# A change to a kernel

A Trainium2 kernel in raw Bass. Each change is traced through the code before it is run; then its result is given, and at the end why.

## The inputs

From the reference program:

~~~python
D_MODEL = 1024
BATCH = 1
SEQ = 1024
DEPTH = 1
DEC_BATCH = 8
DEC_SEQ = 8
PAST_LEN = 1024
PAGE_SIZE = 128
D_MIX = D_MODEL
HEAD_DIM = 64
H_GLA = (3 * D_MIX) // (8 * HEAD_DIM)
GLA_DK = HEAD_DIM // 2
GLA_DV = HEAD_DIM
GLA_LR = 16
GLA_GATE_NORM = 16.0
GLA_CHUNK = 64
GLA_W = H_GLA * GLA_DV
POOL_WIDTH = D_MIX // 4
POOL_WINDOWS = (2, 4, 8, 16)
POOL_GROUP = POOL_WIDTH // 4
POOL_HIST = 16 - 1
H_FOX = (3 * D_MIX) // (8 * HEAD_DIM)
FOX_W = H_FOX * HEAD_DIM
Q_BLOCK = 128
N_META = 16
EPS = 1e-6
SPLIT_SIZES = (H_GLA * GLA_DK, H_GLA * GLA_DK, GLA_W, GLA_LR, GLA_W,
               POOL_WIDTH, POOL_WIDTH,
               FOX_W, FOX_W, FOX_W, H_FOX, FOX_W)
D_IN = sum(SPLIT_SIZES)
SPLIT_IDX = tuple(sum(SPLIT_SIZES[:i + 1]) for i in range(len(SPLIT_SIZES) - 1))
kernel_name = "hymba_gla_pool_fox_step"
_drawn_inputs = setup_inputs
def setup_inputs(seed: int = 0) -> dict:
    key = jax.random.key(seed)
    ks = jax.random.split(key, 24)
    n_pages = PAST_LEN // PAGE_SIZE
    n_used = DEC_BATCH * n_pages
    n_phys = (n_used * 5) // 4
    nrm = jax.random.normal
    page_table = jax.random.permutation(ks[0], n_phys)[:n_used].reshape(DEC_BATCH, n_pages).astype(jnp.int32)
    fox_bias_base = jnp.linspace(1.0, 4.0, H_FOX)[None, :]
    return {
        "x_prompt": nrm(ks[1], (BATCH, SEQ, D_MODEL), jnp.float32),
        "x_sample": nrm(ks[2], (DEC_BATCH, DEC_SEQ, D_MODEL), jnp.float32),
        "cache_fox_k": nrm(ks[3], (DEPTH, n_phys, PAGE_SIZE, H_FOX, HEAD_DIM), jnp.float32),
        "cache_fox_v": nrm(ks[4], (DEPTH, n_phys, PAGE_SIZE, H_FOX, HEAD_DIM), jnp.float32),
        "cache_fox_logf": jax.nn.log_sigmoid(2.0 + 0.5 * nrm(ks[5], (DEPTH, n_phys, PAGE_SIZE, H_FOX), jnp.float32)),
        "state_gla": 0.5 * nrm(ks[6], (DEPTH, DEC_BATCH, H_GLA, GLA_DK, GLA_DV), jnp.float32),
        "state_pool": nrm(ks[7], (DEPTH, DEC_BATCH, POOL_HIST, POOL_WIDTH), jnp.float32),
        "page_table": page_table,
        "meta_tokens": nrm(ks[8], (N_META, D_MODEL), jnp.float32),
        "norm_pre": 1.0 + 0.05 * nrm(ks[9], (DEPTH, D_MODEL), jnp.float32),
        "norm_post": 1.0 + 0.05 * nrm(ks[10], (DEPTH, D_MODEL), jnp.float32),
        "w_in": nrm(ks[11], (DEPTH, D_MODEL, D_IN), jnp.float32) * D_MODEL ** -0.5,
        "gla_w_up": nrm(ks[12], (DEPTH, GLA_LR, H_GLA * GLA_DK), jnp.float32) * GLA_LR ** -0.5,
        "gla_b_gate": 0.1 * nrm(ks[13], (DEPTH, H_GLA * GLA_DK), jnp.float32),
        "gla_norm": 1.0 + 0.05 * nrm(ks[14], (DEPTH, GLA_DV), jnp.float32),
        "pool_w": nrm(ks[15], (DEPTH, 4, POOL_GROUP, POOL_GROUP), jnp.float32) * POOL_GROUP ** -0.5,
        "pool_scale": 1.0 + 0.1 * nrm(ks[16], (DEPTH, POOL_WIDTH), jnp.float32),
        "fox_b_f": fox_bias_base + 0.3 * nrm(ks[17], (DEPTH, H_FOX), jnp.float32),
        "w_out": nrm(ks[18], (DEPTH, D_MIX, D_MODEL), jnp.float32) * D_MIX ** -0.5,
    }
def setup_inputs(seed=0):
    import zlib
    import numpy as np
    out = dict(_drawn_inputs(seed))
    spreads = {}
    factors = {'cache_fox_logf': 3.956}
    for name, (base, spread) in spreads.items():
        noise = np.random.default_rng([zlib.crc32(name.encode()), seed]).standard_normal(out[name].shape)
        drawn = base * np.exp(spread * noise) if base else spread * noise
        out[name] = __import__('jax').numpy.asarray(drawn.astype(out[name].dtype))
    for name, factor in factors.items():
        out[name] = (out[name] * factor).astype(out[name].dtype)
    return out
~~~

## The kernel

This version passes the check below. Parts that the changes do not touch are left out, as marked.

~~~python
from contextlib import ExitStack
import concourse.bass as bass
from concourse import mybir
F32 = mybir.dt.float32
F32R = mybir.dt.float32r
BF16 = mybir.dt.bfloat16
I32 = mybir.dt.int32
ALU = mybir.AluOpType
ACT = mybir.ActivationFunctionType
AX = mybir.AxisListType
P = 128
D = 1024
# ... lines 13 to 17 left out
NT = LP + NS
TH = NT // 3
NTILE = SEQ // P
H, HD = 6, 64
DK, DV = 32, 64
LR = 16
PAGE, NPAGE = 128, 8
PAST = PAGE * NPAGE
HIST = 15
CH = 64
NCH = SEQ // CH
EPS = 1e-6
GATE = 1.0 / 16.0
NEG = -1e30
SLOT = 384
W_GQ, W_GK, W_GV, W_LR, W_GG = 0, 192, 384, 768, 784
W_PV, W_PG, W_FQ, W_FK, W_FV, W_FF, W_FG = 1168, 1424, 1680, 2064, 2448, 2832, 2838
CHUNKS = [[(W_LR, 0, LR), (W_FF, LR, H)]]
CHUNKS += [[(W_GV + P * i, 0, P)] for i in range(3)]
CHUNKS += [[(W_PV + P * i, 0, P)] for i in range(2)]
CHUNKS += [[(W_GK, 0, P)], [(W_GQ, 0, P)], [(W_GQ + P, 0, 64), (W_GK + P, 64, 64)]]
CHUNKS += [[(W_FK + P * i, 0, P)] for i in range(3)]
CHUNKS += [[(W_FQ + P * i, 0, P)] for i in range(2)]
CHUNKS += [[(W_FV + P * i, 0, P)] for i in range(3)]
CHUNKS += [[(W_GG + P * i, 0, P)] for i in range(3)]
CHUNKS += [[(W_PG + P * i, 0, P)] for i in range(2)]
CHUNKS += [[(W_FG + P * i, 0, P)] for i in range(3)]
CHUNKS += [[(W_FQ + 2 * P, 0, P)]]
C_LF, C_GV, C_PV, C_GKA, C_GQA, C_QKB = 0, 1, 4, 6, 7, 8
C_FK, C_FV, C_GG, C_PG, C_FG = 9, 14, 17, 20, 22
NCHUNK = len(CHUNKS)
C_FQ = [12, 13, NCHUNK - 1]
GATES = list(range(C_GG, C_FG + 3))
GBLOCKS = [(NMETA + P * j, P) for j in range(NTILE)] + [(LP, NS), (0, NMETA)]
PIECES = [(NMETA, SLOT), (NMETA + SLOT, SLOT), (NMETA + 2 * SLOT, NT - NMETA - 2 * SLOT)]
def side_jobs():
    s = {c: [] for c in range(NCHUNK)}
    s[1] = [("gate", g, t) for g in range(2) for t in range(3)]
    s[6] = []
    s[4] = [("v_rows", b) for b in range(10)] + [("hist",), ("pool_last", 0), ("logf_rows",), ("page_prefix",)]
    s[5] = [("pool_last", 1)] + [("pool", 0, i) for i in range(3)]
    s[6] += [("pool", 1, i) for i in range(3)]
    s[8] = [("kd_rows", i) for i in range(5)] + [("state", 0)]
    gla = [("sample_q",)]
    for j in range(NTILE):
        if j:
            gla += [("out", j - 1)]
        gla += [("scores", j), ("state", 2 * j + 1), ("state", 2 * j + 2)]
    gla += [("sample_scores",), ("out", 7), ("sample_out",), ("sample_state", 0), ("sample_state", 1)]
    for c in range(4):
        s[9 + c] = gla[(0, 10, 20, 28)[c]:(10, 20, 28, len(gla))[c]]
    s[13] = [("meansq", i, q) for i in range(3) for q in range(3)]
    s[14] = [("k_rows", t) for t in range(9)]
    s[16] = [("fv_rows", t) for t in range(10)]
    return s
# ... lines 73 to 79 stand in the diff
def p1_chunks(j):
    m = NMETA + P * (j + 1)
    n = -(-m // 512)
    edges = [(m * i // n + 15) // 16 * 16 for i in range(n)] + [m]
    return list(zip(edges[:-1], edges[1:]))
QUARTER = 256
QUARTERS = [(p, q) for p in range(3) for q in range(4)]
P1_UNITS = [(j, c) for j in range(NTILE) for c in range(len(p1_chunks(j)))]
def score_width(j):
    return NMETA + P * (j + 1)
def turn_units(p, q):
    return [(p, q, s) for s in range(q + 2)]
SAMPLE_THIRDS = [(0, 344), (344, 688), (688, 1024)]
def sample_keys(b):
    return [("R", ("page_kT", b, i, p)) for i in range(2) for p in range(3)]
def sample_turns(b):
    return [("R", ("s_probsT", b, 0)), ("R", ("s_probsT", b, 1))]
def sample_products(b):
    items = [("R", ("s_attend", b - 1))] if b else []
    items += [("L", (b + 1, i)) for i in range(3)] if 1 <= b < NB - 1 else []
    return items + ([("R", ("s_scores", b, i)) for i in range(3)] if b < NB else [])
def plan():
    order = []
    def scored(p, q):
        return [(p, j, c) for j, c in P1_UNITS if j // 2 == q]
    def score(p, j, c):
        if c + 1 < len(p1_chunks(j)):
            return [("S", ("P1", p, j, c))], []
        return [("S", ("P1", p, j, c)), ("N", (p, j))], [("M", (p, j))]
    late = []
    for u in scored(0, 0):
        items, exps = score(*u)
        order += items
        late += exps
    order += late + sample_keys(0)[:3]
    late = []
    for u in scored(0, 1):
        items, exps = score(*u)
        order += items
        late += exps
    order += sample_keys(0)[3:]
    behind = []
    for n_q, (p, q) in enumerate(QUARTERS):
        if n_q:
            order += late
            late = []
        if 2 <= n_q <= NB + 2:
            order += sample_products(n_q - 2)
        if behind:
            order += [("V", unit) for unit in behind] + [("R", ("sum",) + behind[0][:2])]
# ... lines 130 to 138 left out
        after = 2 if q == 3 else 0
# ... lines 140 to 190 left out
def build(nc, a, o):
    with ExitStack() as ctx:
        def sb(name, shape, dt=F32):
            return ctx.enter_context(nc.sbuf_tensor(name, shape, dt))
        def sem(name):
            return ctx.enter_context(nc.semaphore(name))
        def stage(*tensors):
            with ExitStack() as s:
                return [s.enter_context(nc.sbuf_tensor(n, d, t)) for n, d, t in tensors]
        _, wol_a = stage(("pad_y", [P, 8 * NT], F32), ("wol_a", [P, 6, D], F32R))
# ... lines 201 to 205 left out
        ident = sb("ident", [P, P])
# ... lines 207 to 242 left out
        PS = ctx.enter_context(nc.psum_tensor("PS", [P, 8, 512], F32))
# ... lines 244 to 247 left out
        _, kpage, pagesB, kT, sprob, q_diag, sprobT0, rows_even, nf_b, PT, rows_odd = stage(
# ... lines 249 to 253 left out
        _, yh0, yl0, yh1, yl1, xres, zout, woh, wol_b, gpost = stage(
# ... lines 255 to 258 left out
        _, wuh, wul, _, low_h, low_l = stage(
            ("pad_c", [P, 2 * NT], F32), ("wuh", [P, GW], F32R), ("wul", [P, GW], F32R),
            ("pad_d", [P, 2 * NT - 2 * GW], F32), ("low_h", [P, NT], F32R), ("low_l", [P, NT], F32R))
        wo_raw_a, _, wo_raw_b = stage(("wo_raw_a", [P, 6, D], F32), ("pad_b", [P, 6 * NT + 8 * D], F32),
# ... lines 263 to 299 left out
        rstd, refine = RA[:, 4 * D:4 * D + 9], RA[:, 4 * D + 9:4 * D + 18]
# ... lines 301 to 320 left out
        sq_done, sqv_done, rms_done, xs_done = sem("sq_done"), sem("sqv_done"), sem("rms_done"), sem("xs_done")
        wg_half, whi_half = sem("wg_half"), sem("whi_half")
        refined, xs_pool, gpre_full, gpre_done = sem("refined"), sem("xs_pool"), sem("gpre_full"), sem("gpre_done")
# ... lines 324 to 364 left out
        def bank(key):
            return PS[:, place(key)[0], :]
# ... lines 367 to 378 left out
        def drained(eng, key):
            _, free, before = place(key)
# ... lines 381 to 383 left out
        def chunk_psum(c):
            return PS[:, 3 * (c % 2):3 * (c % 2) + 3, 0:TH]
# ... lines 386 to 389 left out
        def s_slot(user):
            n = slot_of(user)
            return PS[:, 2 * n:2 * n + 2, :].rearrange("p b t -> p (b t)")
        def s_head(user, i):
            return PS[:, 2 * slot_of(user) + i, :]
# ... lines 395 to 397 left out
        def s_taken(pe, user):
# ... lines 399 to 401 left out
            if last[0] == "P1":
                pe.wait_ge(p1_done, P1S.index(last) + 1)
# ... lines 404 to 444 left out
        def o_quarter():
            return PS[:, 4, 0:QUARTER]
# ... lines 447 to 449 left out
        XORDER = [NTILE] + list(range(NTILE))
        def x_halves(i):
            t = XORDER[i]
            for half in range(2):
                ks = slice(4 * half, 4 * half + 4)
                src = PS[:, (6, 1)[i % 2] + half, :].rearrange("p (k t) -> p k t", t=P)
# ... lines 456 to 459 left out
        def x_scaled(eng, i):
            if i in SCALED_POOL:
                eng.wait_ge(xs_pool, SCALED_POOL.index(i) + 1)
            else:
                eng.wait_ge(xs_done, SCALED_DVE.index(i) + 1)
# ... lines 465 to 475 left out
        def first_out(t):
            n_, col = ((3, 0), (4, 0), (4, 2 * P), (5, 0))[t]
            return PS[:, n_, col:col + FIRST_COLS[t].stop - FIRST_COLS[t].start]
        def low_out(t, rows=64):
            return PS[0:rows, (0, 5, 0, 1)[t], 0:FIRST_COLS[t].stop - FIRST_COLS[t].start]
# ... lines 481 to 494 left out
        def _(sp):
# ... lines 496 to 510 left out
            for i, t in enumerate(XORDER):
# ... lines 512 to 635 left out
                    s_ready(sp, ("T", 2, 2, 3))
                elif k == 7:
                    sp.wait_ge(p1_done, len(P1S))
                sp.dma_start(wo_raw[k], wo_src[k]).then_inc(d_wo[k], 16)
            sp.dma_start(gpost[:, :], a["norm_post"][0:1, :].to_broadcast([P, D])).then_inc(d_post, 16)
            for n, t in enumerate(PROJ):
                m = P if t < NTILE else NS
                rows = slice(P * t, P * t + P)
                x, y = ((a["x_prompt"][0, rows], o["y_p"][0, rows]) if t < NTILE else
                        (a["x_sample"].rearrange("b t n -> (b t) n"), o["y_s"].rearrange("b t n -> (b t) n")))
                if n:
                    sp.wait_ge(y_done, 2 * n)
                sp.dma_start(xres[0:m, :], x).then_inc(d_xres, 16)
                for half in range(2):
                    cols = slice(D // 2 * half, D // 2 * half + D // 2)
                    sp.wait_ge(y_done, 2 * n + half + 1)
                    sp.dma_start(y[:, cols], zout[0:m, cols]).then_inc(d_y, 16)
            sp.wait_ge(d_y, 32 * len(PROJ))
            sp.wait_ge(d_k_out, 16 * 10)
            sp.wait_ge(d_state_out, 16 * NB)
            sp.wait_ge(d_pool_out, 16 * (NB + 1))
            sp.wait_ge(d_out, 16 * (3 + 1 + 2 + 10))
        @block.gpsimd
        def _(pool):
            g = pool
            n = [0]
            def link(ins):
                n[0] += 1
                ins.then_inc(pool_step, 1)
                g.wait_ge(pool_step, n[0])
            link(g.memset(wr[:, 0, :, LR + H:32], 0.0))
            g.memset(eps[:, :], EPS).then_inc(wz, 1)
            g.memset(w_up, 0.0).then_inc(wup_zero, 1)
            def keep(ap, pattern, base, mult, fill=0.0, op=ALU.is_ge, last=False):
                ins = g.affine_select(out=ap, in_=ap, compare_op=op, fill=fill, base=base, pattern=pattern,
                                      channel_multiplier=mult)
                if last:
                    ins.then_inc(consts_set, 1)
                else:
                    link(ins)
            g.dma_start(pidx[:, :], a["page_table"].rearrange("b (g a) -> (b g) a", a=1)).then_inc(d_idx, 16)
            g.dma_start(ptab[:, :], a["page_table"].rearrange("(a b) g -> a (b g)", a=1)).then_inc(d_ptab, 16)
            link(g.memset(one[:, :], 1.0))
            for m in (ident, identb):
                link(g.memset(m[:, :], 0.0))
                keep(m[:, :], [[-1, P]], 0, 1, 1.0, ALU.not_equal, last=m is identb)
            g.wait_ge(d_idx, 16)
            g.indirect_dma_start(QK[0:NS, 3, 0:PAGE * H], None,
                                 a["cache_fox_logf"][0].rearrange("g p h -> g (p h)"),
                                 bass.IndirectOffsetOnAxis(ap=pidx[:, 0:1], axis=0)).then_inc(d_lf, 16)
            w_scale(g, 1)
# ... lines 687 to 693 stand in the diff
            link(g.memset(E[64:P, 5, :], 0.0))
            for i in range(4):
                r = slice(64 * (i % 2), 64 * (i % 2) + 64)
                g.dma_start(pool_w[r, i // 2, r], a["pool_w"][0, i]).then_inc(d_poolw, 16)
            g.wait_ge(xt_full, 2 * 9)
            w_low(g, 2)
            link(g.memset(reset, 1.0))
            link(g.memset(reset[:, 0:1], 0.0))
            link(g.memset(reset[:, NMETA:LP].rearrange("p (c t) -> p c t", t=CH)[:, :, 0:1], 0.0))
            link(g.memset(reset[:, LP:NT].rearrange("p (c t) -> p c t", t=TS)[:, :, 0:1], 0.0))
            g.memset(ones_row, 1.0).then_inc(consts_set, 1)
            link(g.memset(page_before[:, :], 1.0))
            pb = page_before[:, :].rearrange("p (b g) -> p b g", g=NPAGE)
            keep(pb, [[-NPAGE, NB], [0, NPAGE]], 0, 1)
            keep(pb, [[NPAGE, NB], [1, NPAGE]], -1, -1)
            link(g.memset(head_of[:, :], 1.0))
            keep(head_of[:, :], [[-DK, 4]], 0, 1)
            keep(head_of[:, :], [[DK, 4]], DK - 1, -1)
            link(g.memset(causal[:, :], 1.0))
            keep(causal[:, :], [[1, CH]], CH, -1)
            keep(causal[0:CH, :], [[1, CH]], 0, -1, last=True)
            link(g.memset(causal_s[:, :], 1.0))
            cs = causal_s[:, :].rearrange("p (b t) -> p b t", t=TS)
            keep(cs, [[TS, NB], [1, TS]], 0, -1)
            keep(cs, [[-TS, NB], [0, TS]], 0, 1)
            link(g.memset(same_seq[:, :], 1.0))
            keep(same_seq[:, :], [[-TS, NB]], 0, 1)
            keep(same_seq[:, :], [[TS, NB]], TS - 1, -1)
            link(g.memset(block_mean[:, :], 0.0))
            for r in (slice(0, 64), slice(64, P)):
                link(g.memset(block_mean[r, r], 1.0 / DV))
            g.memset(pmax[:, :, :, :], -3e38).then_inc(pmax_low, 1)
            link(g.memset(mask_neg[:, :], 0.0))
            keep(mask_neg[:, :], [[-1, P]], 0, 1, NEG)
            link(g.memset(mask_new[:, :], 0.0))
            keep(mask_new[:, :], [[-1, TS]], 0, 1, NEG)
            link(g.memset(pick_q[:, :], 0.0))
            pq = pick_q[:, :].rearrange("p (h i q) -> p h i q", i=4, q=TS)[:, :, 0:2, :]
            keep(pq, [[0, 3], [0, 2], [1, TS]], 0, -1, 1.0, ALU.not_equal, last=True)
            v_cache = a["cache_fox_v"][0].rearrange("g p h d -> g p (h d)")
            def load_values(b, i):
                u = b % 2
                if b >= 2 and i == 0:
                    drained(g, ("s_attend", b - 2))
                for page in range(3 * i, min(3 * i + 3, NPAGE)):
                    g.dma_start(v_pages[u][:, page, :], cache_page(g, v_cache, NPAGE * b + page)).then_inc(d_v[u], 16)
                if i == 2:
                    new = VR[TS * b:TS * b + TS, NTILE, :]
                    g.dma_start(v_new[:, u, :], new).then_inc(d_v[u], 16)
            for c in range(3, NCHUNK):
                w_low(g, c)
# ... lines 745 to 773 left out
        def _(act):
            n = [0]
            def link(ins):
                n[0] += 1
                ins.then_inc(act_step, 1)
                act.wait_ge(act_step, n[0])
            def x_squares(i):
                t = XORDER[i]
                act.wait_ge(d_x[t], 16 if t < NTILE else 32)
                m = n_of(t)
                if i:
                    act.wait_ge(sq_done, SQUARED_ACT.index(i))
                act.activation(squares[0:m, :], xrows[0:m, t, :], ACT.Square,
                               accum_out=ssq[0:m, t:t + 1]).then_inc(sq_done, 1)
            def x_roots(i, n_):
                t = XORDER[i]
                m = n_of(t)
                if n_ == 2 and i + 1 in SQUARED_DVE:
                    act.wait_ge(sq_done, SQUARED_ACT.index(i) + 1)
                    act.wait_ge(sqv_done, SQUARED_DVE.index(i + 1) + 1)
                else:
                    act.wait_ge(sq_done, SQUARED_ACT.index(i + n_ - 1) + 1)
                act.activation(refine[0:m, t:t + n_], ssq[0:m, t:t + n_], ACT.Identity, bias=eps[0:m, :], scale=1.0 / D)
                act.activation(rstd[0:m, t:t + n_], ssq[0:m, t:t + n_], ACT.Sqrt, bias=eps[0:m, :], scale=1.0 / D
                               ).then_inc(rms_done, 1)
# ... lines 799 to 857 left out
            def drain(key):
                kind = key[0]
                if kind == "gate":
                    _, g, t = key
# ... lines 862 to 882 left out
                elif kind == "pool":
                    _, i, q = key
# ... lines 885 to 911 left out
                elif kind == "meansq":
                    _, i, q = key
# ... lines 914 to 924 left out
            def store(c):
# ... lines 926 to 943 left out
                elif c in C_FQ:
# ... lines 945 to 947 left out
                    act.activation(thirds(QK[:, 3 + C_FQ.index(c), :]), src, ACT.Copy, scale=HD ** -0.5).then_inc(done, 1)
                elif c in GATES:
                    act.wait_ge(in_full, c + 1)
                    act.wait_ge(o_normed, 3)
                    if GATES.index(c) >= 2:
                        act.wait_ge(gated, GATES.index(c) - 1)
                    act.activation(thirds(gtmp[GATES.index(c) % 2]), src, ACT.Exp, scale=-1.0).then_inc(gexp_done, 1)
# ... lines 955 to 1003 left out
            def exps(p, j):
                act.wait_ge(nm_done, EI[p, j] + 1)
                if p:
                    act.wait_ge(inv_done, QUARTERS.index((p - 1, j // 2)) + 1)
# ... lines 1008 to 1010 left out
            def squares_out(user):
                t = user[1]
                n_ = PROJ.index(t)
# ... lines 1014 to 1032 left out
                elif k == 6:
                    s_ready(act, ("T", 2, 2, 3))
                act.wait_ge(d_wo[k], 16)
                act.activation(woh[:, k, :], wo_raw[k], ACT.Copy).then_inc(wohi_done, 1)
            def y_high(n_):
                t = PROJ[1 + n_]
                drained(act, ("sum", 2, t // 2))
                if n_ >= 2:
                    s_ready(act, ("proj", PROJ[n_ - 1]))
                act.activation(yh[n_ % 2][:, :, :], Y[:, :, ycol(t):ycol(t) + P], ACT.Copy).then_inc(yhi_done, 1)
            for kind, key in PLAN:
                if kind == "Y":
                    y_high(PROJ.index(key[1]) - 1)
                elif kind == "W":
                    wo_high(key)
                elif kind == "E":
                    squares_out(key)
                elif kind == "M":
                    exps(*key)
                elif kind == "S" and key[0] == "T" and by_act(key[1:]):
                    src, dst = turn_ready(act, key[1:])
                    act.activation(dst, src, ACT.Copy).then_inc(pt_act, 1)
                elif kind != "R":
                    continue
                elif key[0] == "page_kT":
                    _, b, i, p = key
                    src = ring_ready(act, key)
                    act.activation(kT[:, p, 512 * i:512 * i + 512], src, ACT.Copy).then_inc(freed(key), 1)
                elif key[0] == "s_scores" and key[2] == 2:
                    b = key[1]
                    act.wait_ge(smax_done, b + 1)
                    act.activation(sprob[:, b % 2, :], sprob[:, b % 2, :], ACT.Exp, bias=nmax[0:96, b % 2:b % 2 + 1],
                                   accum_out=rsum[0:96, b % 2:b % 2 + 1]).then_inc(sexp_done, 1)
                elif key[0] == "s_probsT":
                    _, b, part = key
                    u = b % 2
                    src = ring_ready(act, key)
                    if part:
                        act.activation(sprobT[u][0:TS, NPAGE, :], src[0:TS, 384:480], ACT.Copy)
                    act.activation(sprobT[u][:, 4 * part:4 * part + 4, :],
                                   src[:, 0:384].rearrange("p (g q) -> p g q", g=4), ACT.Copy).then_inc(freed(key), 1)
        @block.vector
        def _(dve):
            dve.memset(PS[:, 0:4, TH:512], 0.0).then_inc(scores_zero, 1)
            n = [0]
            def link(ins):
                n[0] += 1
                ins.then_inc(dve_step, 1)
                dve.wait_ge(dve_step, n[0])
            def rsqrt(r, f):
# ... lines 1083 to 1100 stand in the diff
            def x_squares(i):
                t = XORDER[i]
                n_ = SQUARED_DVE.index(i)
                dve.wait_ge(d_x[t], 16)
                if n_:
                    dve.wait_ge(sqv_done, n_)
                dve.tensor_tensor_reduce(squares_v, xrows[:, t, :], xrows[:, t, :], 1.0, 0.0, ALU.mult, ALU.add,
                                         ssq[:, t:t + 1]).then_inc(sqv_done, 1)
            def x_low(i):
                for n_, parts in x_halves(i):
                    dve.wait_ge(xhi_done, n_)
                    for src, at in parts:
                        ins = dve.tensor_tensor(xl[at], src, xh[at].bitcast(F32), ALU.subtract)
                    ins.then_inc(xlo_done, 1)
            def lf_rest(t):
                cols = FIRST_COLS[t]
                dve.wait_ge(low_high, t + 1)
                dve.tensor_tensor(low_l[0:64, cols], low_out(t), low_h[0:64, cols].bitcast(F32), ALU.subtract
                                  ).then_inc(lf_low if t < 3 else in_free[0], 1)
            dve.wait_ge(gpre_full, 1)
            dve.tensor_copy(gpre[:, :], PS[:, 5, 0:KT]).then_inc(gpre_done, 1)
            x_scale(0)
            x_scale(1)
            x_scale(2)
            x_low(0)
            x_low(1)
            x_low(2)
# ... lines 1128 to 1133 stand in the diff
            x_scale(5)
            lf_rest(0)
            x_squares(8)
            x_low(5)
            x_scale(7)
            x_low(6)
            lf_rest(1)
            x_low(7)
            x_low(8)
            lf_rest(2)
            w_scale(dve, 2)
            dve.wait_ge(consts_set, 1)
            dve.wait_ge(wup_zero, 1)
            dve.tensor_reduce(w_up[:, H * DK:H * DK + H, None], ident[0:64, 0:64].rearrange("p (i r) -> p r i", r=32)[:, LR:LR + H, :],
                              AX.X, ALU.add).then_inc(wup_sel, 1)
            dve.wait_ge(wup_high, 1)
            dve.tensor_tensor(wul[0:64, :], w_up, wuh[0:64, :].bitcast(F32), ALU.subtract).then_inc(wup_low, 1)
            def split_heads(j):
                c0, m = GBLOCKS[j]
                if j >= 2:
                    dve.wait_ge(ring_full, RI[("out", j - 2)] + 1)
                for g, r, n_ in ((0, P, 4), (1, 64, 2)):
                    ins = dve.tensor_tensor(q_heads[j % 2][0:r, 4 * g:4 * g + n_, 0:m],
                                            E[0:r, g, c0:c0 + m][:, None, :].to_broadcast([r, n_, m]),
                                            head_of[0:r, 0:n_, None].to_broadcast([r, n_, m]), ALU.mult)
                ins.then_inc(qheads_done, 1)
            def drain(key):
                kind = key[0]
                if kind == "page_prefix":
                    src = ring_ready(dve, key)
                    dve.wait_ge(page_scanned, H)
                    dve.scalar_tensor_tensor(out=page_F, in0=page_F, scalar=-1.0,
                                             in1=src[0:NS, 0:H, None].to_broadcast([NS, H, PAGE]),
                                             op0=ALU.mult, op1=ALU.subtract).then_inc(freed(key), 1)
                elif kind == "hist":
                    src = ring_ready(dve, key)
                    for i in range(2):
                        ins = dve.tensor_copy(hx[i][:, :, 0:HIST], src[:, 128 * i:128 * i + NB * HIST].rearrange(
                            "p (b t) -> p b t", b=NB))
                    ins.then_inc(freed(key), 1)
                elif kind == "state":
                    c = key[1]
                    src = ring_ready(dve, key)
                    if c >= 3 and c % 2:
                        split_heads((c + 1) // 2)
                    if c == 0:
                        dve.tensor_copy(gstate[:, 0, 0, :], src[:, 0:DV])
                        dve.tensor_copy(gstate[0:64, 0, 1, :], src[0:64, DV:2 * DV]).then_inc(freed(key), 1)
                        return
                    drained(dve, ("state", c - 1))
                    for g, r in ((0, P), (1, 64)):
                        ins = dve.scalar_tensor_tensor(out=gstate[0:r, c % 3, g, :], in0=gstate[0:r, (c - 1) % 3, g, :],
                                                       scalar=ebend[0:r, g, c:c + 1], in1=src[0:r, DV * g:DV * g + DV],
                                                       op0=ALU.mult, op1=ALU.add)
# ... lines 1188 to 1211 left out
                elif kind == "sample_q":
# ... lines 1213 to 1224 left out
                    link(dve.tensor_reduce(es[:, :, None], es_all, AX.X, ALU.add))
                elif kind == "sample_state":
# ... lines 1227 to 1233 left out
                    dve.tensor_tensor(part, part, src[:, 0:H * DV].rearrange("p (h v) -> p h v", h=H),
                                      ALU.add).then_inc(freed(key), 1)
            def store(c):
# ... lines 1237 to 1257 left out
                elif c == C_QKB:
# ... lines 1259 to 1272 left out
                    dve.tensor_copy(repeat.rearrange("p h (i k) -> p h i k", i=4),
                                    ident[:, :].rearrange("p (h k) -> p h k", h=4)[:, :, None, :].to_broadcast([P, 4, 4, DK])
                                    ).then_inc(repeat_done, 1)
                elif c in GATES:
                    g = gtmp[GATES.index(c) % 2]
                    dve.wait_ge(gexp_done, GATES.index(c) + 1)
# ... lines 1279 to 1293 left out
                    link(dve.tensor_scalar(g, g, 1.0, None, ALU.add))
                    link(dve.reciprocal(g, g))
                    chunk_stored(dve, c)
                    dve.tensor_tensor(y, y, g if c >= C_FG else g[:, NMETA:NT], ALU.mult).then_inc(gated, 1)
            def pool_windows(i):
# ... lines 1299 to 1308 left out
                def add(dst, src, r, w):
                    for v, pa, pb_, n_, cut in views:
                        t = {"v": v, "a": pa, "b": pb_}
                        ins = dve.tensor_tensor(cut(t[dst], r, 2 * w - 1, n_), cut(t[src], r, 2 * w - 1, n_),
                                                cut(t[src], r, w - 1, n_ - w), ALU.add)
                    link(ins)
                every, low, high = slice(0, P), slice(0, 64), slice(64, P)
                add("a", "v", every, 1)
                if i == 0:
                    add("b", "a", high, 2)
                    ends = ((low, "a", 2), (high, "b", 4))
                else:
                    add("b", "a", every, 2)
                    add("a", "b", every, 4)
                    add("b", "a", high, 8)
# ... lines 1324 to 1333 left out
            def extra(c):
# ... lines 1335 to 1338 left out
                if c == 2:
# ... lines 1340 to 1344 left out
                    for g, r in ((0, P), (1, 64)):
                        b = E[0:r, 4 + g, :]
                        link(dve.tensor_tensor_scan(b, reset[0:r, :], E[0:r, g, :], 0.0, ALU.mult, ALU.add))
# ... lines 1348 to 1352 left out
                    dve.tensor_tensor_scan(f_sum[:, :], reset[0:H, LP:NT], logf[:, LP:NT], 0.0, ALU.mult, ALU.add
                                           ).then_inc(b_done, 1)
                    link(dve.tensor_tensor_scan(fcum[:, 0:LP], ones_row[0:H, :], logf[:, 0:LP], 0.0, ALU.mult, ALU.add))
                if c == 3:
# ... lines 1357 to 1364 left out
                    for h in range(H):
                        dve.tensor_tensor_scan(page_F[:, h, :], ones_row[:, 0:PAGE], page_lf[:, :, h], 0.0,
                                               ALU.mult, ALU.add).then_inc(page_scanned, 1)
# ... lines 1368 to 1411 left out
            def row_max(user):
                _, p, j, c = user
# ... lines 1414 to 1418 left out
                for i in range(2):
                    ins = dve.tensor_tensor_reduce(score_rows(j, i)[:, c0:c1], s_head(user, i)[:, 0:c1 - c0],
                                                   nf_rows[p][i][:, c0:c1], 1.0, -3e38, ALU.add, ALU.max,
                                                   pmax[:, j, i, c:c + 1])
                ins.then_inc(p1_done, 1)
            def tile_max(p, j):
                dve.wait_ge(p1_done, P1S.index(("P1", p, j, len(p1_chunks(j)) - 1)) + 1)
# ... lines 1426 to 1428 left out
            def inverse(p, q):
# ... lines 1430 to 1433 left out
                dve.reciprocal(row_inv[:, two, :], row_sum[:, two, :]).then_inc(inv_done, 1)
# ... lines 1435 to 1441 left out
            def finish(user):
                t = user[1]
                n_ = PROJ.index(t)
# ... lines 1445 to 1458 left out
                for cols in halves:
                    dve.scalar_tensor_tensor(out=zout[0:m, cols], in0=zout[0:m, cols], scalar=zstat[0:m, 1:2],
                                             in1=xres[0:m, cols], op0=ALU.mult, op1=ALU.add).then_inc(y_done, 1)
            for kind, key in PLAN:
# ... lines 1463 to 1475 left out
                elif kind == "V" and key[2] == key[1] + 1:
                    p, q, _ = key
# ... lines 1478 to 1481 left out
                if key[0] == "sum":
                    _, p, q = key
                    src = ring_ready(dve, key)
                    dve.wait_ge(o_free, QUARTERS.index((p, q)) + 1)
# ... lines 1486 to 1489 left out
                elif key[0] == "s_scores":
                    _, b, i = key
# ... lines 1492 to 1498 left out
                    dve.tensor_tensor_reduce(sprob[:, u, c0:c1], src[0:96, 0:c1 - c0], sprob[:, u, c0:c1], 1.0, -3e38,
                                             ALU.add, ALU.max, smax[:, u, i:i + 1]).then_inc(freed(key), 1)
# ... lines 1501 to 1505 left out
                elif key[0] == "s_attend":
# ... lines 1507 to 1509 left out
                    link(dve.reciprocal(rinv[0:96, u:u + 1], rsum[0:96, u:u + 1]))
# ... lines 1511 to 1523 left out
        def _(pe):
# ... lines 1525 to 1534 left out
            def x_transposes(i):
                t = XORDER[i]
                m = n_of(t)
                x_scaled(pe, i)
                for half in range(2):
                    if i >= 2:
                        pe.wait_ge(xlo_done, 2 * (i - 2) + half + 1)
                    for n_ in range(4):
                        k = 4 * half + n_
                        ins = pe.transpose(PS[:, (6, 1)[i % 2] + half, P * n_:P * n_ + m], xrows[0:m, t, P * k:P * k + P],
                                           ident[0:m, 0:m])
                    ins.then_inc(xt_full, 1)
            def low_rank(t):
                cols = FIRST_COLS[t]
                if t == 2:
                    pe.wait_ge(lf_low, 1)
                elif t == 0:
                    pe.wait_ge(whi_done, scaled_at(0))
                    pe.wait_ge(wlo_done, scaled_at(0))
                pe.wait_ge(xlo_done, 2 * FIRST_ROWS[t])
                for k in range(KT):
                    both = (low_out(t), wh[:, 0, k, 0:64], xh[:, k, cols])
                    rest = (low_out(t, 32), wh[:, 0, k, 0:32], xl[:, k, cols])
                    if k:
                        pe.matmul(*rest, start=False, stop=False)
                    ins = pe.matmul(*both, start=(k == 0), stop=(k == KT - 1))
                    if k == 0:
                        pe.matmul(*rest, start=False, stop=False)
                ins.then_inc(in_full if t == 3 else lf_full, 1)
            def first_chunk(t, rows_between=None):
                cols, out = FIRST_COLS[t], first_out(t)
                if t == 3:
                    pe.wait_ge(lf_low, 2)
                pe.wait_ge(xhi_done, 2 * FIRST_ROWS[t])
                for k in range(KT):
                    if t == 0 and k == 0:
                        pe.wait_ge(whi_half, 1)
                    elif t == 0 and k == 4:
                        pe.wait_ge(whi_done, scaled_at(1))
                    pe.matmul(out, wh[:, 1, k, :], xh[:, k, cols], start=(k == 0), stop=False)
                    if t:
                        pe.matmul(out, wl[:, 1, k, :], xh[:, k, cols], start=False, stop=False)
                if rows_between is not None:
                    x_transposes(rows_between)
                pe.wait_ge(xlo_done, 2 * FIRST_ROWS[t])
                for k in range(KT):
                    ins = pe.matmul(out, wh[:, 1, k, :], xl[:, k, cols], start=False, stop=(t > 0 and k == KT - 1))
                if t == 0:
                    pe.wait_ge(wlo_done, scaled_at(1))
                    for k in range(KT):
# ... lines 1585 to 1599 stand in the diff
                low_rank(1)
                first_chunk(2, 7)
                x_transposes(8)
                low_rank(2)
                low_rank(3)
                first_chunk(3)
            def project_in(c):
                pe.wait_ge(wlo_done, c + 1)
                pe.wait_ge(whi_done, c + 1)
                chunk_stored(pe, c - 2)
                jobs = SIDE[c - 1]
                first, last = STEPS.get(c - 1, (3, 3 * KT))
                given = 0
                for t in range(3):
                    cols = slice(TH * t, TH * t + TH)
                    m = chunk_width(c)
                    out = PS[0:m, 3 * (c % 2) + t, 0:TH]
                    for k in range(KT):
                        high, low = wh[:, c % 2, k, 0:m], wl[:, c % 2, k, 0:m]
                        pe.matmul(out, high, xh[:, k, cols], start=(k == 0), stop=False)
                        pe.matmul(out, high, xl[:, k, cols], start=False, stop=False)
                        ins = pe.matmul(out, low, xh[:, k, cols], start=False, stop=(k == KT - 1))
                        if (t, k) == (2, KT - 1):
                            ins.then_inc(in_full, 1)
                        step = KT * t + k + 1
                        upto = len(jobs) * (min(max(step, first), last) - first) // (last - first)
                        if upto < len(jobs):
                            upto -= (upto - given) % 2
                        for key in jobs[given:upto]:
                            side(key)
                        given = upto
            def side(key):
                kind = key[0]
                out = ring_take(pe, key)
                if kind == "gate":
                    _, g, t = key
                    if (g, t) == (0, 0):
                        chunk_stored(pe, C_LF)
                        pe.wait_ge(wup_low, 1)
                    m = P if g == 0 else 64 + H
                    cols = slice(TH * t, TH * t + TH)
                    for n_, (w, x) in enumerate(((wuh, low_h), (wuh, low_l), (wul, low_h))):
                        ins = pe.matmul(out[0:m, 0:TH], w[0:64, P * g:P * g + m], x[0:64, cols], start=(n_ == 0), stop=(n_ == 2))
                elif kind == "logf_rows":
                    pe.wait_ge(b_done, 1)
                    for t in range(9):
                        m = P if t < NTILE else NMETA + NS
                        ins = pe.transpose(out[0:m, H * t:H * t + H], logf[:, P * t:P * t + m], ident[0:H, 0:H])
                elif kind == "page_prefix":
                    pe.wait_ge(page_scanned, H)
                    pe.wait_ge(consts_set, 3)
                    ins = pe.matmul(out[0:NS, 0:H], page_before[:, :], page_F[:, :, PAGE - 1], start=True, stop=True)
                elif kind == "v_rows":
# ... lines 1653 to 1658 left out
                    for i in range(3):
                        ins = pe.transpose(out[0:m, P * i:P * i + P], Y[:, i, col:col + m], ident[:, :])
                elif kind == "hist":
                    pe.wait_ge(d_hist, 16)
                    m = NB * HIST
                    for i in range(2):
                        ins = pe.transpose(out[:, 128 * i:128 * i + m], hist_rows[:, P * i:P * i + P], ident[0:m, 0:m])
                elif kind == "pool_last":
                    i = key[1]
                    chunk_stored(pe, C_PV + i)
                    pe.transpose(out[0:HIST, 0:P], pv[:, LP - HIST:LP], ident[:, :])
                    ins = pe.transpose(out[0:NS, P:2 * P], pv[:, LP:NT], ident[:, :])
                elif kind == "pool":
                    _, i, q = key
# ... lines 1673 to 1676 left out
                elif kind == "kd_rows":
# ... lines 1678 to 1683 left out
                    for n_, b in enumerate((2 * i, 2 * i + 1)):
                        col, m = GBLOCKS[b]
                        pe.transpose(out[0:m, 256 * n_:256 * n_ + P], E[:, 4, col:col + m], ident[:, :])
                        ins = pe.transpose(out[0:m, 256 * n_ + P:256 * n_ + 256], E[:, 5, col:col + m], ident[:, :])
# ... lines 1688 to 1759 left out
                elif kind == "meansq":
                    _, i, q = key
# ... lines 1762 to 1764 left out
                elif kind in ("k_rows", "fv_rows"):
# ... lines 1766 to 1772 left out
                    for i in range(3):
                        ins = pe.transpose(out[0:m, P * i:P * i + P], src[:, i, col:col + m], ident[:, :])
# ... lines 1775 to 1778 left out
            def page_kT(key):
                _, b, i, p = key
                out = ring_take(pe, key)
                for n_, g in enumerate(range(4 * i, 4 * i + 4)):
                    if p == 0:
                        pe.wait_ge(d_k[g], 16 * (b + 1))
                    ins = pe.transpose(out[:, P * n_:P * n_ + P], kpage[:, g, P * p:P * p + P], ident[:, :])
                ins.then_inc(ring_full, 1)
            def sample_scores(key):
                _, b, i = key
# ... lines 1789 to 1804 left out
            def sample_probsT(key):
                _, b, part = key
# ... lines 1807 to 1809 left out
                for g in range(4):
                    c0 = PAGE * (4 * part + g)
                    ins = pe.transpose(out[:, 96 * g:96 * g + 96], sprob[:, u, c0:c0 + PAGE], ident[0:96, 0:96])
                if part:
                    ins = pe.transpose(out[0:TS, 384:480], sprob[:, u, PAST:PAST + TS], ident[0:96, 0:96])
# ... lines 1815 to 1829 left out
            def sample_outT(key):
                drained(pe, ("s_attend", key[1]))
                out = ring_take(pe, key)
                pe.transpose(out[:, 0:96], s_rows, ident[0:96, 0:96]).then_inc(ring_full, 1)
            chunk_stored(pe, NCHUNK - 2)
            pe.wait_ge(halves_done, 8)
            def top_scores(user):
                _, p, j, c = user
# ... lines 1838 to 1854 left out
            def turn(user):
                _, p, q, s = user
                s_taken(pe, user)
                out = s_slot(user)
                for a_ in range(2):
# ... lines 1860 to 1862 left out
                    for n_, (b, tiles) in enumerate(key_blocks(q, s)):
# ... lines 1864 to 1866 left out
                        for i in range(2):
                            at = 2 * QUARTER * n_ + P * (len(tiles) * i + tiles.index(a_))
                            ins = pe.transpose(out[0:w, at:at + P], score_rows(j, i)[:, c0:c0 + w], ident[:, :])
                ins.then_inc(s_full, 1)
            def attend(unit):
                p, q, s = unit
                n_q = QUARTERS.index((p, q))
# ... lines 1874 to 1887 left out
            def inverse_rows(key):
                _, p, q = key
                out = ring_take(pe, key)
                pe.wait_ge(inv_done, QUARTERS.index((p, q)) + 1)
                for i in range(2):
                    for a_ in range(2):
                        ins = pe.matmul(out[64 * i:64 * i + 64, P * a_:P * a_ + P],
                                        row_inv[:, 2 * q + a_, i:i + 1].to_broadcast([P, HD]), ident[:, :],
                                        start=True, stop=True)
                ins.then_inc(ring_full, 1)
            def project_out(user):
# ... lines 1899 to 1916 left out
                n_ = PROJ.index(t) - 1
# ... lines 1918 to 1957 left out
def kernel(**inputs):
# ... lines 1959 to 1971 left out
    return tuple(r.results[0][f"out_{name}_dram"] for name, _ in OUTPUTS)
~~~

## The check

Each version is built for the chip and then run in the instruction-level simulator with its race detector on. The run must end, and the outputs must be finite and agree with the reference within bounds. A version can fail by a data race, a semaphore race, a deadlock, NaN or inf, wrong values, a read of memory that it has not written, or a refusal by the build. The simulator fills memory that was never written with NaN and refuses most reads of bytes that still belong to an earlier tile. The race detector takes semaphore waits and drains, with what follows from them, as order. Queue order serves between TensorE's matmuls and transposes, except in the row-tile case below; on another engine it does not order a compute instruction's write after an earlier compute instruction's read, whatever the distance. It also counts as data races, when nothing orders them, two engines on one PSUM bank and 32-partition quadrant, reads included; two matmuls from different row tiles of one tiling mode into one bank and quadrant; and two Pool instructions in which different Q7 cores both read or both write the same 16 partitions, the cores being counted from each operand's start partition. A wait on an engine's compute instruction covers its earlier compute instructions. Most reads of SBUF or PSUM bytes last written under another tensor's name are refused, padding included.

## Change 1, to the kernel above

~~~diff
--- before.py
+++ after.py
@@ -73,7 +73,7 @@
 FIRST_COLS = [slice(0, NMETA + 2 * P), slice(NMETA + 2 * P, NMETA + 4 * P), slice(NMETA + 4 * P, NMETA + 6 * P),
               slice(NMETA + 6 * P, NT)]
 FIRST_ROWS = [3, 5, 7, 9]
-SCALED_DVE, SCALED_POOL = [0, 1, 2, 3, 5, 7], [4, 6, 8]
+SCALED_DVE, SCALED_POOL = [0, 1, 2, 3, 4, 5, 7], [6, 8]
 SQUARED_ACT, SQUARED_DVE = [0, 1, 2, 3, 4, 5, 7], [6, 8]
 STEPS = {1: (1, 10), 4: (2, 24), 5: (17, 24), 6: (14, 24), 8: (12, 24), 13: (8, 20), 14: (12, 24), 16: (6, 24)}
 SIDE = side_jobs()
@@ -687,7 +687,7 @@
             w_scale(g, 0)
             for i in SCALED_POOL:
                 t = XORDER[i]
-                g.wait_ge(refined, SCALED_POOL.index(i) + 1)
+                g.wait_ge(refined, i // 2 - 1)
                 g.tensor_scalar(xrows[:, t, :], xrows[:, t, :], rstd[:, t:t + 1], refine[:, t:t + 1],
                                 ALU.mult, ALU.mult).then_inc(xs_pool, 1)
             link(g.memset(pool_w[:, :, :], 0.0))
@@ -1083,18 +1083,23 @@
                 link(dve.reciprocal(r, r))
                 link(dve.scalar_tensor_tensor(out=f, in0=f, scalar=r, in1=r, op0=ALU.mult, op1=ALU.mult))
                 link(dve.tensor_scalar(f, f, -0.5, 1.5, ALU.mult, ALU.add))
+            def refine_two(i):
+                t = XORDER[i]
+                r, f = rstd[:, t:t + 2], refine[:, t:t + 2]
+                dve.wait_ge(rms_done, 3 + (i - 1) // 2)
+                link(dve.reciprocal(r, r))
+                link(dve.tensor_tensor(f, f, r, ALU.mult))
+                link(dve.tensor_tensor(f, f, r, ALU.mult))
+                dve.tensor_scalar(f, f, -0.5, 1.5, ALU.mult, ALU.add).then_inc(refined, 1)
             def x_scale(i):
                 t = XORDER[i]
                 m = n_of(t)
-                dve.wait_ge(rms_done, SCALED_DVE.index(i) + 1)
                 if i < 3:
+                    dve.wait_ge(rms_done, i + 1)
                     rsqrt(rstd[0:m, t:t + 1], refine[0:m, t:t + 1])
                 else:
-                    r, f = rstd[:, t:t + 2], refine[:, t:t + 2]
-                    link(dve.reciprocal(r, r))
-                    link(dve.tensor_tensor(f, f, r, ALU.mult))
-                    link(dve.tensor_tensor(f, f, r, ALU.mult))
-                    dve.tensor_scalar(f, f, -0.5, 1.5, ALU.mult, ALU.add).then_inc(refined, 1)
+                    if i % 2:
+                        refine_two(i)
                     dve.wait_ge(refined, (i - 1) // 2)
                 dve.tensor_scalar(xrows[0:m, t, :], xrows[0:m, t, :], rstd[0:m, t:t + 1], refine[0:m, t:t + 1],
                                   ALU.mult, ALU.mult).then_inc(xs_done, 1)
@@ -1128,6 +1133,7 @@
             w_low(dve, 1)
             w_low(dve, 0)
             x_scale(3)
+            x_scale(4)
             x_squares(6)
             x_low(3)
             x_low(4)
@@ -1585,15 +1591,25 @@
                         ins = pe.matmul(out, wl[:, 1, k, :], xh[:, k, cols], start=False, stop=(k == KT - 1))
                 if t == 3:
                     ins.then_inc(in_full, 1)
+            def keep_busy(n):
+                for _ in range(n):
+                    pe.matmul(PS[:, 5, P:2 * P], ident[:, :], ident[:, :], start=True, stop=True)
             def first_chunks():
                 pe.wait_ge(d_gpre, 16)
                 pe.transpose(PS[:, 5, 0:KT], gpre_rows, ident[0:KT, 0:KT]).then_inc(gpre_full, 1)
-                for i in range(3):
-                    x_transposes(i)
+                keep_busy(10)
+                x_transposes(0)
+                keep_busy(4)
+                x_transposes(1)
+                keep_busy(2)
+                x_transposes(2)
+                keep_busy(3)
                 first_chunk(0)
                 low_rank(0)
+                keep_busy(2)
                 x_transposes(3)
                 x_transposes(4)
+                keep_busy(4)
                 first_chunk(1)
                 x_transposes(5)
                 x_transposes(6)
~~~

### Trace

1. The diff, hunk by hunk.
 - Hunk 1: `SCALED_DVE` becomes [0,1,2,3,4,5,7] and `SCALED_POOL` becomes [6,8]. This touches `xs_done`, `xs_pool` and the `xrows` tile of i=4.
 - Hunk 2: the Pool wait on `refined` becomes `i // 2 - 1`.
 - Hunk 3: `refine_two(i)` is split out of `x_scale`. The `rms_done` threshold is now `i + 1` or `3 + (i - 1) // 2`.
 - Hunk 4: the Vector engine calls `x_scale(4)` after `x_scale(3)`.
 - Hunk 5: `keep_busy(n)` is added on PE, with n fp32 matmuls of `ident` by `ident` into `PS[:, 5, P:2 * P]` (bank 5, columns 128 to 255, all four quadrants). It is called with 10, 4, 2, 3, 2 and 4.

2. Hunk 1, consumers. `x_scaled` for i=4 now takes the `xs_done` branch with `SCALED_DVE.index(4) + 1` = 5. The Vector engine's increments of `xs_done` come in the order 0,1,2,3,4,5,7, giving 1 to 7. The fifth is x_scale(4), as needed. i=5 waits for 6 and i=7 for 7, both matching. On Pool, i=6 gives `xs_pool` 1 and i=8 gives 2, which `SCALED_POOL.index(i) + 1` requests. Counts agree. Any further user of these lists lies in lines left out.

3. Hunk 2, thresholds. Pool waits `refined >= 2` for i=6 and `refined >= 3` for i=8. `refined` is incremented by refine_two(3), (5) and (7), so the values are 1, 2 and 3. The pair refined at i=5 covers t = XORDER[5] = 4 and t+1 = 5, and XORDER[6] = 5. The pair at i=7 covers t = 6 and 7, and XORDER[8] = 7. Pool therefore reads columns that are finished.

4. Hunk 3, does a changed `rms_done` threshold let a read run early? The old values were `SCALED_DVE.index(i) + 1` with the old list: 1, 2, 3 for i = 0, 1, 2 and 4, 5, 6 for i = 3, 5, 7. The new values are 1, 2, 3 from `i + 1`, and 3+1=4, 3+2=5, 3+3=6. They are identical. x_scale(4) needs no roots of its own: refine_two(3) treats t = 2 and 3, and XORDER[4] = 3.

5. Is `refine` for x_scale(4) visible? It waits `refined >= (4 - 1) // 2` = 1, which the last instruction of refine_two(3) raises. The Trainium skill's VectorE page says a same-engine read after write needs the semaphore, and here there is one. x_scale(3) waits 1, x_scale(5) waits 2, x_scale(7) waits 3, each after its own refine_two. No cycle appears: `refined` is raised by the same queue before each wait.

6. Who else touches `xrows[:, 3, :]`? ScalarE squares it for i=4 (SQUARED_ACT holds 4). The roots for the pair (3,4) wait on `sq_done`, and refine_two(3) waits `rms_done >= 4`, so the scaling write follows that read. The former Pool writer is gone for this tile. PE transposes of i=4 wait `xs_done >= 5`. Closed.

7. Deadlock over hunk 4: x_scale(4) depends only on refine_two(3), which depends on `rms_done` 4 from ScalarE. `x_low(3)` and `x_low(4)` stay behind it as before, and PE's x_transposes(3) and (4) wait on `xlo_done` 4 and 6 at most, from x_low(1) and x_low(2), which precede. No new cycle.

8. Hunk 5, operand legality. `ident` is [128,128] F32, the output is [128,128] fp32 within one 2 KiB bank (bytes 512 to 1023), and start and stop are both true. `ident` was already read by the preceding `pe.transpose`; the wait for it belongs to lines left out, and the new matmuls queue behind that transpose's use. Nothing reads the product.

9. Does `start=True` in bank 5 disturb an open group? `first_out` uses banks 3, 4, 4 and 5 for t = 0 to 3. `low_out` uses 0, 5, 0 and 1. Bank 5 groups are low_rank(1) and first_chunk(3), and both come after the last keep_busy, which precedes first_chunk(1). x_transposes go to banks 6,7 or 1,2. PE's stream is in program order, so no accumulation is lost. Columns 128 to 255 are overwritten by a group that opens with `start=(k == 0)`.

10. Which other engine uses bank 5 in this window? The Vector engine runs
 `dve.wait_ge(gpre_full, 1)`
 `dve.tensor_copy(gpre[:, :], PS[:, 5, 0:KT]).then_inc(gpre_done, 1)`.
 This reads bank 5, partitions 0 to 127. PE runs
 `pe.transpose(PS[:, 5, 0:KT], gpre_rows, ...).then_inc(gpre_full, 1)`
 and directly after it `keep_busy(10)`, with no wait between. The increment that frees the copy also leaves PE free to issue ten writes to the same bank.

11. Could a line order them? Copy before matmuls would need PE to wait on `gpre_done`, on a later Vector semaphore, or on a semaphore that another engine raises after waiting for one of these. The first such wait on PE in this stretch is in `x_transposes(0)`: `x_scaled(pe, 0)` waits `xs_done >= 1`, and it stands after all ten matmuls. Matmuls before copy would need the copy to wait on something raised after them; `gpre_full` is raised by the transpose, before them. Neither direction exists.

12. Do disjoint columns excuse it? The copy reads columns 0 to 7 and the matmuls write 128 to 255, so bytes do not overlap. The Trainium skill's PSUM page says a TensorE write and a VectorE read in one bank and quadrant collide whatever the address, so guarding must be by bank and quadrant. The check also counts that pair as a data race. In the version before, x_transposes(0) followed the transpose, and wrote banks 6 and 7 only after `xs_done >= 1`, which trails the copy.

13. The later calls. keep_busy(4) follows x_transposes(0), where PE has waited `xs_done >= 1`. x_scale(0) comes after the copy on the Vector queue, and a wait covers earlier instructions, so the copy is finished. The same cover serves the calls with 2, 3, 2 and 4. `lf_rest(0)` reads `low_out(0)`, bank 0, and `x_halves` reads banks 6, 7, 1 and 2. No other printed reader of bank 5 falls in the window, so these calls close.

14. Weighing. Semaphore arithmetic, refinement pairs and accumulation all hold. The fault is the first call, `keep_busy(10)`, against the Vector copy of `PS[:, 5, 0:KT]`: nothing orders the pair on any schedule. Numbers would probably be right in the simulator, but the detector should report a PSUM bank conflict very early. The forecast is a data race.

Verdict before the run: it fails with a data race (chance of passing: 4 in 100).

### Result

The version failed with a data race.

~~~text
PsumBankConflict: PSUM bank conflict (core 0): DVE READ(PS) and the earlier PE WRITE(PS) both use PSUM bank 5, partitions 0-31, and nothing orders them: the earlier instruction is PE instruction #10 and engine DVE is only synchronized with PE instructions through #1.
Prior Instruction I-4503 :  PE Matmult out=[dt.float32@PS_set+2688:[[4096, 128], [1, 128]]] in=[dt.float32@ident_set:[[128, 128], [1, 128]], dt.float32@ident_set:[[128, 128], [1, 128]]] start_tensor_calc=True stop_tensor_calc=True tile_size=(128, 128) tile_position=(0, 0) 
Current Instruction I-3297 : DVE TensorCopy wait:S[gpre_full]>=1 out=[dt.float32@small_set:[[44, 128], [1, 8]]] in=[dt.float32@PS_set+2560:[[4096, 128], [1, 8]]]  update:S[gpre_done]++1
~~~

## Trying a fix

Steps 10 to 12 found it: the message's PE instruction #10 is one of the `keep_busy(10)` writes, the DVE TensorCopy waits only for `gpre_full`, covering PE through #1, and both use bank 5. A PE wait on `gpre_done` supplies the missing order.

~~~diff
--- before.py
+++ after.py
@@ -1598,4 +1598,5 @@
                 pe.wait_ge(d_gpre, 16)
                 pe.transpose(PS[:, 5, 0:KT], gpre_rows, ident[0:KT, 0:KT]).then_inc(gpre_full, 1)
+                pe.wait_ge(gpre_done, 1)
                 keep_busy(10)
                 x_transposes(0)
~~~

The copy of `PS[:, 5, 0:KT]` raises `gpre_done` itself, so every `keep_busy` matmul now follows that read. No deadlock arises: the copy needs only `gpre_full`, raised before the new wait, and earlier Vector work needs no PE result from after it. No count or space changes. Later bank 5 readers, such as `lf_rest(1)`, follow the last `keep_busy`. The remaining risk is a fault of the rescaled tile 3 in left-out lines; it looks small. Chance of passing: 92 in 100.

The patched version passed the check.

The pass confirms that ordering the `keep_busy` writes after the copy removes the conflict; the patched version was not run on a chip. The patch cures the fault and keeps every hunk. It gives up the overlap of the first ten matmuls with the Vector copy. Calling `keep_busy(10)` before the transpose would also order the pair, since `gpre_full` would then cover those matmuls; that was not run.

## Why change 1 failed

The deciding rule, from the message and the Trainium skill's PSUM page, is that two engines need an order per bank and 32-partition quadrant, even at disjoint columns. Before the change, PE wrote nothing to bank 5 between the transpose and its wait for `xs_done`, which trails the copy.

A chip would be harmed when the two overlap: the PSUM page gives `PSUM_COLLISION`, status 1004 and wrong data for the reader, here `gpre`. The chip case is not run.

The trace in hindsight. Steps 10 to 12 decided it, and they hold. Recounted, the `xs_done` targets 5, 6 and 7, the `refined` thresholds 2 and 3, the `rms_done` values 4, 5 and 6, and the `xlo_done` waits up to 4 and 6 hold as well. Step 8 left the wait for `ident` to lines not printed, and step 2 left other users of the lists there. The patched version keeps all five hunks and adds one wait, so its pass settles those doubts for the check, though no hunk was run alone. The trace named no second fault, and the run showed none.

To carry over. When TensorE writes are added behind an instruction whose semaphore releases another engine's access to PSUM, check that they go to another bank or to other quadrants than that access, or that a wait orders the two, such as a PE wait for the access to end; separate columns are not enough.
